# A change to a kernel

A Trainium2 kernel in Tile. Each change is traced through the code before it is run; then its result is given, and at the end why.

## The inputs

From the reference program:

~~~python
D_MODEL = 1024
BATCH = 1
SEQ = 512
DEPTH = 2
N_META = 16
D_MIX = D_MODEL
D_CONV = D_MIX // 2
CONV_WIDTH = 31
N_HEADS = 8
HEAD_DIM = 64
D_ATTN = N_HEADS * HEAD_DIM
N_IDX_HEADS = 8
IDX_DIM = 64
TOPK_MAX = 256
ROPE_THETA = 10000.0
Q_BLOCK = 64
POS_BLOCK = 128
LN_EPS = 1e-5
IDX_SCALE = IDX_DIM ** -0.5
IDX_W_SCALE = N_IDX_HEADS ** -0.5
DEEPNORM_ALPHA = (2.0 * DEPTH) ** 0.25
DEEPNORM_BETA = (8.0 * DEPTH) ** -0.25
IN_SIZES = [D_CONV, D_CONV, D_CONV, D_ATTN, D_ATTN, D_ATTN, D_ATTN,
            N_IDX_HEADS * IDX_DIM, IDX_DIM, N_IDX_HEADS]
D_IN = sum(IN_SIZES)
IN_SPLITS = [sum(IN_SIZES[:i + 1]) for i in range(len(IN_SIZES) - 1)]
DEPTH_2 = 1
ATT_HEADS = 8
ATT_KV_HEADS = 2
ATT_HEAD_DIM = 64
ATT_GROUP = ATT_HEADS // ATT_KV_HEADS
ATT_Q_DIM = ATT_HEADS * ATT_HEAD_DIM
ATT_KV_DIM = ATT_KV_HEADS * ATT_HEAD_DIM
WINDOW = 128
ATT_BLOCK = 128
ROPE_DIM = ATT_HEAD_DIM // 4
ROPE_THETA_2 = 500000.0
GLA_HEADS = 4
GLA_KEY_DIM = D_MODEL // 2
EPS = 1e-6
def setup_inputs(seed=0):
    out = dict(first_inputs(seed))
    for name, value in second_inputs(seed + 1).items():
        if name != "x":
            out[name + "_2"] = value
    return out
def setup_inputs(seed=0):
    import zlib
    import numpy as np
    out = dict(_drawn_inputs(seed))
    spreads = {}
    factors = {'conv_b': 8.0,
     'conv_ln_g': 8.0,
     'conv_ln_b': 8.0,
     'post_ln_g': 2.948,
     'post_ln_b': 2.848,
     'attn_sink_2': 64.0,
     'norm_ple_2': 10.952,
     'gla_gate_up_fwd_2': 4.27,
     'gla_gate_bias_fwd_2': 2.753,
     'gla_gate_up_bwd_2': 5.565,
     'gla_gate_bias_bwd_2': 2.76,
     'gla_norm_2': 4.999,
     'norm_ffn_2': 3.688}
    for name, (base, spread) in spreads.items():
        noise = np.random.default_rng([zlib.crc32(name.encode()), seed]).standard_normal(out[name].shape)
        drawn = base * np.exp(spread * noise) if base else spread * noise
        out[name] = __import__('jax').numpy.asarray(drawn.astype(out[name].dtype))
    for name, factor in factors.items():
        out[name] = (out[name] * factor).astype(out[name].dtype)
    return out
~~~

## The kernel

This version passes the check below. Parts that the changes do not touch are left out, as marked.

~~~python
import contextlib
import itertools
import math
import numpy as np
import concourse.bass as bass
import concourse.tile as tile
from concourse import mybir
F32 = mybir.dt.float32
F32R = mybir.dt.float32r
I32 = mybir.dt.int32
U32 = mybir.dt.uint32
BF16 = mybir.dt.bfloat16
# ... lines 13 to 15 left out
PSUM = bass.MemoryType.PSUM
DRAM = bass.MemoryType.DRAM
D = 1024
S = 512
NM = 16
L = S + NM
KT = D // 128
# ... lines 23 to 26 left out
BIG = 1e30
NEG_MARK = -3e38
WCOL = dict(a=0, g=512, zc=1024, q=1536, k=2048, v=2560, za=3072, qi=3584, kiwi=4096)
def constants():
# ... lines 31 to 38 left out
    fill = np.zeros((128, L), f)
    fill[:, L - 128:] = np.where(c <= p, 0.0, -BIG)
    base = np.eye(128, dtype=f)
    c1 = np.concatenate([cosT, sinT, fill, fill - f(BIG)], 1)
# ... lines 43 to 52 left out
    same = (p // 64) == (c // 64)
    tri_f = np.where(same & (p <= c), 1.0 / 16, 0).astype(f)
    tri_b = np.where(same & (p >= c), 1.0 / 16, 0).astype(f)
    after = np.where(p > c, 1, 0).astype(f)
    wm = np.concatenate([np.where(c >= p, 0, -BIG), np.zeros((128, 128)), np.where(c <= p, 0, -BIG)], 1)
    c2 = np.concatenate([perm, tri_f, tri_b, after, wm, invc[:, None], sgn[:, None]], 1)
    c3 = np.concatenate([np.tile(np.arange(512), (128, 1)), 128 * np.arange(4)[None, :] + p], 1)
    return dict(c_base=base.astype(f), c_1=np.ascontiguousarray(c1, dtype=f), c_2=np.ascontiguousarray(c2, dtype=f),
                c_3=np.ascontiguousarray(c3, dtype=f))
class Net:
    def __init__(self, tc, I, out, dbg=None, upto=99):
# ... lines 64 to 71 stand in the diff
        self.pos = 0
    def levels(self, *names):
        base = max([self.tc.cur_priority] + list(getattr(self, "prio", {}).values()))
        self.prio = {n: base + 20000 * k for k, n in enumerate(names)}
        self.cur = None
    @contextlib.contextmanager
    def lvl(self, name):
        old = self.cur
        self.go(name)
        yield
        self.go(old)
    def go(self, name):
        if self.cur is not None:
            self.prio[self.cur] = self.tc.cur_priority
        self.tc.cur_priority = self.prio[name]
        self.cur = name
    def sb(self, shape, name, tag=None, bufs=None, dt=F32):
        kw = {}
        if bufs is not None:
            kw["bufs"] = bufs
        return self.pool.tile(shape, dt, name=name, tag=tag or name, **kw)
    def ps(self, shape, name="s", tag="s", bufs=4):
        return self.psum.tile(shape, F32, name=name, tag=tag, bufs=bufs)
    def dump(self, name, ap):
        if self.dbg is not None and name in self.dbg:
            self.nc.sync.dma_start(self.dbg[name], ap)
    def bg(self, n):
        for _ in range(min(n, len(self.bgq) - self.pos)):
# ... lines 100 to 102 left out
    def load_w(self, w2d, c0, n, kt=KT, half=False):
        with self.lvl("w"):
            raw = self.sb([128, kt, n], "raw", bufs=3)
            wv = w2d.rearrange("(t p) c -> p t c", p=128)[:, :, c0:c0 + n]
            if half:
                self.nc.sync.dma_start(raw[:, 0:kt // 2], wv[:, kt // 2:])
                self.nc.sync.dma_start(raw[:, kt // 2:], wv[:, 0:kt // 2])
            else:
                self.nc.sync.dma_start(raw, wv)
        return raw
    def split_w(self, raw_view, kt=KT, m=128):
        nc = self.nc
        with self.lvl("w"):
            wh = self.sb([128, kt, m], "wh", bufs=3, dt=F32R)
            wl = self.sb([128, kt, m], "wl", bufs=3, dt=F32R)
            nc.scalar.copy(wh, raw_view)
            nc.vector.tensor_sub(wl, raw_view, wh.bitcast(F32))
        return wh, wl
    def proj(self, w, m, x, kt, segs):
        nc = self.nc
        wh, wl = w
        xh, xl = x
        n = segs[0][1] - segs[0][0]
        ps = self.ps([128, len(segs), 512], "pp", "pp", 2)
# ... lines 127 to 133 left out
    def proj_tiles(self, w2d, c0, ncol, x, kt, segs, half=False):
        for cc in range(0, ncol, 256):
            n = min(256, ncol - cc)
            raw = self.load_w(w2d, c0 + cc, n, kt, half)
# ... lines 138 to 140 left out
    def hilo(self, hi, lo, src):
        self.nc.scalar.copy(hi, src)
        self.nc.vector.tensor_sub(lo, src, hi.bitcast(F32))
    def transposes_to(self, xh, xl, col, src, rows=128):
        nc = self.nc
        for g in range(2):
            ps = self.ps([128, 4, 128], "tp")
# ... lines 148 to 152 left out
    def rope(self, ps, out, cos, sin, rows=128):
# ... lines 154 to 165 left out
        nc.scalar.activation(tmp, x, AF.Tanh, scale=0.5)
# ... lines 167 to 172 left out
    def layer(self, l):
        nc, I = self.nc, self.I
# ... lines 175 to 177 left out
        T = L - q0
# ... lines 179 to 206 left out
        cv = self.sb([128, 4, T], "cv")
# ... lines 208 to 214 left out
        def p_ag(c):
            self.go("ag")
            ps = []
            for n in ("a", "g"):
                raw = self.load_w(w_in, WCOL[n] + 128 * c, 128)
                ps.append(self.proj(self.split_w(raw), 128, hT, KT, fsegs))
            th = self.sb([128, L], "th", "rl", 3)
# ... lines 222 to 229 left out
        def p_idx():
            self.go("idx")
            raw = self.load_w(w_in, WCOL["kiwi"], 72)
# ... lines 233 to 243 left out
            for e, ps in self.proj_tiles(w_in, WCOL["qi"], 512, hT, KT, ((NM, L),)):
                self.rope(ps, qiT[:, e, :], C[:, NM:], SN[:, NM:])
        accs = [self.sb([128, NM + 128 * (i + 1) + 4], "acc", f"acc{i}") for i in range(4)]
        def scores(i):
# ... lines 248 to 263 left out
            for x0 in range(0, 4, hb):
# ... lines 265 to 269 left out
                for p in range(2):
                    rl = self.sb([128, hb, mw], "rl", bufs=3)
# ... lines 272 to 280 left out
        def topk(i):
# ... lines 282 to 296 left out
        qk = self.sb([128, 2, 4, L], "qk")
        qT, kT = qk[:, 0], qk[:, 1]
        v = self.sb([128, 4, 512], "v")
        vM = self.sb([NM, 512], "vM")
# ... lines 301 to 316 left out
                pt = self.ps([128, 4, 128], "tp")
# ... lines 318 to 328 left out
        def attn_meta():
            sm = self.sb([NM, 8, NM], "smm", "up")
# ... lines 331 to 338 left out
            mx = self.sb([NM, 8], "mxm")
# ... lines 340 to 357 left out
        def attn(i):
# ... lines 359 to 369 left out
            mx = self.sb([128, 2, 4], "mx", bufs=2)
# ... lines 371 to 378 left out
            def pv(p, x0, sm):
                pt = self.ps([128, 4, 128], "tp")
# ... lines 381 to 384 left out
                pT = self.sb([128, 4, 128], "pT", bufs=4)
# ... lines 386 to 393 left out
            for x0 in range(0, 4, hb):
# ... lines 395 to 401 left out
                for p in range(2):
                    xs = slice(x0, x0 + hb)
                    sm = big[:, 2 * ((x0 // hb) % 2) + p, :hb * mw].rearrange("p (x k) -> p x k", x=hb)
# ... lines 405 to 426 left out
            for p in range(2):
                pt = self.ps([128, 4, 128], "tp")
                for x in range(4):
                    nc.tensor.transpose(pt[:NM, x, :], smm[:, p, x, :], self.ident)
                pT = self.sb([128, 4, 128], "pT", bufs=4)
# ... lines 432 to 441 left out
        szc = self.sb([128, 4, T], "szc")
# ... lines 443 to 446 left out
        def p_za():
            self.go("rest")
            for e, ps in self.proj_tiles(w_in, WCOL["za"], 512, hT, KT, qsegs):
                tmp = self.sb([128, T], "th", "rl", 3)
                self.silu2(seg(sza[:, e, :]), ps, seg(tmp))
        def p_zc():
            self.go("rest")
            for e, ps in self.proj_tiles(w_in, WCOL["zc"], 512, hT, KT, qsegs):
                tmp = self.sb([128, T], "th", "rl", 3)
                self.silu2(seg(szc[:, e, :]), ps, seg(tmp))
        phases = dict(ag0=lambda: p_ag(0), ag1=lambda: p_ag(1), ag2=lambda: p_ag(2), ag3=lambda: p_ag(3), idx=p_idx, sc=p_scores, topk=p_topk, k=p_k, q=p_q, v=p_v, att=p_att, za=p_za, zc=p_zc)
        for n in self.seq:
            phases[n]()
        self.go("tail")
# ... lines 461 to 466 left out
        for t in range(nt):
            ps = self.ps([128, 512], "tp")
            for c in range(4):
                nc.tensor.transpose(ps[:tw, c * 128:(c + 1) * 128], cv[:, c, t * tw:(t + 1) * tw], self.ident)
            x = self.sb([128, 512], "xct", "pT" if t < 4 else "rl", 4 if t < 4 else 3)
            nc.scalar.copy(x[:tw], ps[:tw])
            nc.vector.bn_stats(cst[:tw, t, :], ps[:tw])
            nc.vector.bn_aggr(cmv[:tw, t, :], cst[:tw, t, :])
            xt.append(x)
# ... lines 476 to 480 left out
        for c in range(4):
            pr = self.ps([128, ns, 512], "pp", "pp", 2)[:, :, :T // ns]
            for t in range(nt):
                nc.tensor.transpose(pr[:, t // per, (t % per) * tw:(t % per + 1) * tw], xt[t][:tw, c * 128:(c + 1) * 128],
                                    self.ident[:tw, :tw])
            nc.scalar.activation(seg(cv[:, c, :]), pr, AF.Identity, scale=cvec[:, c, 32:33], bias=cvec[:, c, 33:34])
            th = self.sb([128, T], "th", "rl", 3)
            self.silu2(cv[:, c, :], cv[:, c, :], th)
            nc.vector.scalar_tensor_tensor(cv[:, c, :], cv[:, c, :], 0.25, szc[:, c, :], op0=ALU.mult, op1=ALU.mult)
        yc = [self.sb([128, 4, T], n, t, dt=F32R) for n, t in (("ych", "u"), ("ycl", "szc"))]
        for c in range(4):
            self.hilo(yc[0][:, c, :], yc[1][:, c, :], cv[:, c, :])
        ya = [self.sb([128, 4, T], n, "sm", 2, dt=F32R) for n in ("yah", "yal")]
        for col, r, src in rows_out:
            pt = self.ps([128, 4, 128], "tp")
            for k in range(4):
                nc.tensor.transpose(pt[:, k, :r], src[:r, k * 128:(k + 1) * 128], self.ident[:r, :r])
            yt = self.sb([128, 4, 128], "yt", "pT", 4)
# ... lines 499 to 504 stand in the diff
            zM = self.sb([NM, D], "zM")
            stM = self.sb([NM, 8, 6], "stM", "up")
        for e, ps in self.proj_tiles(w_out, 0, D, y, KT, fsegs if q0 == 0 else ((0, S),), half=True):
            ot = self.sb([128, T], "ot", "rl", 3)
            for k in range(2):
                nc.vector.scalar_tensor_tensor(seg(ot), seg(hT[k][:, e, q0:].bitcast(F32)), ALPHA, ps if k == 0 else seg(ot),
                                               op0=ALU.mult, op1=ALU.add)
            ec = slice(e * 128, (e + 1) * 128)
            pt = self.ps([128, 4, 128], "tp")
            for i in range(4):
                c0 = NM - q0 + 128 * i
                nc.tensor.transpose(pt[:, i, :], ot[:, c0:c0 + 128], self.ident)
            nc.scalar.copy(z[:, :, ec], pt)
            for i in range(4):
                nc.vector.bn_stats(st[:, i, e, :], z[:, i, ec])
            if l == 0:
                pm = self.ps([NM, 128], "pm")
                nc.tensor.transpose(pm, ot[:, 0:NM], self.ident)
                nc.scalar.copy(zM[:, ec], pm)
                nc.vector.bn_stats(stM[:, e, :], zM[:, ec])
# ... lines 525 to 533 left out
        if l == 0:
            nc.vector.tensor_scalar(zM, zM, sc[:NM, 4, 0:1], sc[:NM, 4, 1:2], op0=ALU.mult, op1=ALU.add)
        for i in range(4):
            if i % 2 == 0:
                nc.vector.tensor_scalar(z[:, i, :], z[:, i, :], sc[:, i, 0:1], sc[:, i, 1:2], op0=ALU.mult, op1=ALU.add)
            else:
                nc.scalar.activation(z[:, i, :], z[:, i, :], AF.Identity, scale=sc[:, i, 0:1], bias=sc[:, i, 1:2])
        if l == 0:
# ... lines 542 to 545 left out
            for e in range(KT):
                nc.tensor.transpose(pm[:, e, :], zM[:, e * 128:(e + 1) * 128], self.ident[:NM, :NM])
            tm = self.sb([128, KT, NM], "tm", "rl", 3)
            nc.vector.tensor_tensor(tm, pm, gv[:, :, None].to_broadcast([128, KT, NM]), op=ALU.mult)
            nc.vector.tensor_tensor(tm, tm, bv[:, :, None].to_broadcast([128, KT, NM]), op=ALU.add)
            self.hilo(nh[:, :, 0:NM], nl[:, :, 0:NM], tm)
            for e in range(KT):
                pt = self.ps([128, 4, 128], "tp")
                for i in range(4):
                    nc.tensor.transpose(pt[:, i, :], z[:, i, e * 128:(e + 1) * 128], self.ident)
                ptf = pt.rearrange("p a b -> p (a b)")
                nc.scalar.activation(nh[:, e, NM:], ptf, AF.Identity, scale=gv[:, e:e + 1], bias=bv[:, e:e + 1])
                tt = self.sb([128, S], "tt", "rl", 3)
# ... lines 559 to 564 stand in the diff
        nc.scalar.activation(dst, src, AF.Square, accum_out=ss)
        nc.vector.tensor_scalar(ss, ss, 1.0 / D, 1e-6, op0=ALU.mult, op1=ALU.add)
        nc.scalar.activation(ss, ss, AF.Sqrt)
        nc.vector.reciprocal(ss, ss)
        nc.vector.scalar_tensor_tensor(dst, src, ss, gain, op0=ALU.mult, op1=ALU.mult)
    def to_tokens(self, ps, evac):
        nc = self.nc
        t = self.sb([128, S], "tt", "rl", 3)
        nc.scalar.copy(t, ps[:, 0, :])
        pt = self.ps([128, 4, 128], "tp")
        for i in range(4):
            nc.tensor.transpose(pt[:, i, :], t[:, 128 * i:128 * (i + 1)], self.ident)
        evac(pt)
    def rope2_tables(self):
# ... lines 579 to 581 left out
        pi = self.sb([128, S], "pi", "rl", 3, dt=I32)
        nc.sync.dma_start(pi, self.bcast(self.I["positions_2"], 128))
        ang = self.sb([128, S], "ang", "pT", 4)
        nc.vector.tensor_copy(ang, pi)
        nc.vector.tensor_scalar(ang, ang, inv, None, op0=ALU.mult)
        k = self.sb([128, S], "kk", "pT", 4)
        magic = 1.5 * 2.0 ** 23
        nc.vector.tensor_scalar(k, ang, 1.0 / (2 * math.pi), magic, op0=ALU.mult, op1=ALU.add)
        nc.vector.tensor_scalar(k, k, magic, None, op0=ALU.subtract)
        c_1 = 6.28125
        c_2 = float(np.float32(np.round((2 * math.pi - c_1) * 2 ** 20) / 2 ** 20))
        c_3 = 2 * math.pi - c_1 - c_2
# ... lines 594 to 600 left out
        nc.vector.tensor_scalar(ang, ang, math.pi / 2, None, op0=ALU.add)
        nc.vector.tensor_scalar(k, ang, math.pi, -2 * math.pi, op0=ALU.is_gt, op1=ALU.mult)
# ... lines 603 to 605 left out
    def rope2(self, ps, out):
        nc = self.nc
        t = self.sb([128, S], "tt", "rl", 3)
        nc.scalar.copy(t, ps[:, 0, :])
        pr = self.ps([128, S], "prot")
        nc.tensor.matmul(pr, self.c2[:, 0:128], t, start=True, stop=True)
        t1 = self.sb([128, S], "t1", "rl", 3)
        nc.vector.tensor_mul(t1, t, self.cs2[:, 0, :])
        nc.vector.tensor_mul(t, pr, self.cs2[:, 1, :])
        nc.vector.tensor_add(out, t1, t)
    def window_attn(self, n):
# ... lines 617 to 624 left out
        mx = self.sb([128, 2, 4], "mx", bufs=2)
        nm = self.sb([128, 2, 4], "mi", bufs=2)
        ssum = self.sb([128, 8], "ssum", bufs=2)
        sms = [self.sb([128, 4, w], "sm", bufs=2) for _ in range(2)]
# ... lines 629 to 652 left out
        for p in range(2):
            for j in range(b0, b1 + 1):
                pt = self.ps([128, 4, 128], "tp")
                for x in range(4):
                    nc.tensor.transpose(pt[:, x, :], sms[p][:, x, 128 * (j - b0):128 * (j - b0 + 1)], self.ident)
                pT = self.sb([128, 4, 128], "pT", bufs=4)
# ... lines 659 to 663 left out
        ya = self.sb([128, 8, 64], "ya", "ya", 2)
        nc.vector.tensor_tensor(ya, po, ssum[:, :, None].to_broadcast([128, 8, 64]), op=ALU.mult)
        pt = self.ps([128, 4, 128], "tp")
# ... lines 667 to 676 left out
        for _ in range(n):
            next(g, None)
    def gla_fwd(self, i):
        nc = self.nc
        tri = (self.c2[:, 128:256], self.c2[:, 256:384])
        after = self.c2[:, 384:512]
# ... lines 683 to 694 left out
        for d in range(2):
            pb = self.ps([128, 4, 128], "pb")
# ... lines 697 to 739 left out
        po = self.ps([128, 2, 512], "pp", "pp", 2)
# ... lines 741 to 753 left out
    def gla_state(self, d, i, st, new, first):
        nc = self.nc
        pst = self.ps([128, 2, 512], "pp", "pp", 2)
# ... lines 757 to 759 left out
        for h in range(4):
            o = pst[:, h // 2, (h % 2) * 256:(h % 2) * 256 + 256]
            if first:
                nc.scalar.copy(st[:, new, h, :], o)
# ... lines 764 to 766 left out
    def gla_norm(self, i, o):
        nc = self.nc
        ss = self.sb([128, 4], "gss", bufs=2)
# ... lines 770 to 776 left out
        nc.vector.tensor_tensor(ov, ov, ss[:, :, None].to_broadcast([128, 4, 256]), op=ALU.mult)
        nc.sync.dma_start(self.onorm[128 * i:128 * (i + 1)], o)
    def gla_bwd(self):
        nc = self.nc
        sbk = self.sb([128, 2, 4, 256], "sb_", "qi")
        for i in (2, 1, 0):
            op = self.sb([128, 1024], "op", "ya", 2)
# ... lines 784 to 786 left out
            po = self.ps([128, 2, 512], "pp", "pp", 2)
# ... lines 788 to 793 left out
            yield
    def second_block(self):
        nc, I = self.nc, self.I
        w_in = I["w_in_2"][0]
        self.levels("w", "crit", "main", "fill")
        self.go("main")
        seg = ((0, S),)
        self.h1d = self.dram.tile([KT, 128, S], F32, name="h1d")
# ... lines 802 to 808 stand in the diff
        nc.scalar.dma_start(self.sink, self.bcast(I["attn_sink_2"], 128))
        gw = self.sb([16, 128], "gw", "rl", 3)
        for k, n in enumerate(("norm_mix_2", "norm_ffn_2")):
            nc.scalar.dma_start(gw[8 * k:8 * k + 8], I[n].rearrange("o (t p) -> (o t) p", p=128))
        pg = self.ps([128, 2, KT], "pgw")
        nc.tensor.transpose(pg.rearrange("p a b -> p (a b)"), gw, self.ident[:16, :16])
        self.gains = self.sb([128, 2, KT], "gains")
        nc.vector.tensor_copy(self.gains, pg)
        mean = self.sb([128, 1], "mean")
        nc.vector.memset(mean, 1.0 / D)
        h = [self.sb([128, 4, S], "h1", "sm", 2) for _ in range(2)]
        pss = self.ps([128, S], "pss")
        for e in range(KT):
            pt = self.ps([128, 4, 128], "tp")
            for i in range(4):
                nc.tensor.transpose(pt[:, i, :], self.z[:, i, e * 128:(e + 1) * 128], self.ident)
            he = h[e // 4][:, e % 4, :]
            nc.scalar.activation(he, pt.rearrange("p a b -> p (a b)"), AF.Identity, scale=self.lnv[:, 0, e:e + 1],
                                 bias=self.lnv[:, 1, e:e + 1])
            nc.sync.dma_start(self.h1d[e], he)
            sq = self.sb([128, S], "sq", "rl", 3)
            nc.vector.tensor_mul(sq, he, he)
            nc.tensor.matmul(pss, mean.to_broadcast([128, 128]), sq, start=(e == 0), stop=(e == KT - 1))
        rs = self.sb([128, S], "rs2", "pT", 4)
        self.rstd(rs, pss, 1e-6)
        xT = (self.sb([128, KT, S], "xTh", "xh", dt=F32R), self.sb([128, KT, S], "xTl", "xl", dt=F32R))
        for e in range(KT):
            he = h[e // 4][:, e % 4, :]
            nc.vector.scalar_tensor_tensor(he, he, self.gains[:, 0, e:e + 1], rs, op0=ALU.mult, op1=ALU.mult)
            self.hilo(xT[0][:, e, :], xT[1][:, e, :], he)
        self.rope2_tables()
        raw = self.load_w(w_in, 512, 256)
        self.k2 = self.sb([128, S], "k2", "kiT")
        self.v2 = self.sb([128, 4, 128], "v2", "vM")
        self.q2 = self.sb([128, 4, S], "q2", "qi")
        self.rope2(self.proj(self.split_w(raw[:, :, 0:128]), 128, xT, KT, seg), self.k2)
        self.to_tokens(self.proj(self.split_w(raw[:, :, 128:256]), 128, xT, KT, seg), lambda pt: nc.scalar.copy(self.v2, pt))
        wq = w_in[:, 0:512].rearrange("(t p) (k c) -> p t k c", p=128, k=2)
        for j in range(2):
            raw = self.sb([128, KT, 2, 128], "raw", bufs=3)
            for k in range(2):
                nc.sync.dma_start(raw[:, :, k, :], wq[:, :, k, 128 * j:128 * j + 128])
            for x in range(2):
                wh = self.sb([128, KT, 2, 64], "wh", bufs=3, dt=F32R)
                wl = self.sb([128, KT, 2, 64], "wl", bufs=3, dt=F32R)
                nc.scalar.copy(wh, raw[:, :, :, 64 * x:64 * x + 64])
                nc.vector.tensor_sub(wl, raw[:, :, :, 64 * x:64 * x + 64], wh.bitcast(F32))
                w = (wh.rearrange("p t k c -> p t (k c)"), wl.rearrange("p t k c -> p t (k c)"))
                self.rope2(self.proj(w, 128, xT, KT, seg), self.q2[:, 2 * j + x, :])
        self.at = self.sb([128, 2, 4, S], "at", "qk", dt=F32R)
        self.dump("q2", self.q2)
        self.dump("k2", self.k2)
        att = self.steps(*[self.window_attn(n) for n in range(4)])
        raw = self.sb([128, KT, 48], "raw", bufs=3)
# ... lines 863 to 866 left out
        ps = self.proj(self.split_w(raw, m=48), 48, xT, KT, seg)
# ... lines 868 to 876 left out
        for e, ps in self.proj_tiles(w_in, 1280, 512, xT, KT, seg):
            nc.scalar.copy(self.gk[:, e, :], ps[:, 0, :])
            self.pull(att, 2)
        self.gv = [self.sb([128, 2, D], "gv0", "szc"), self.sb([128, 2, D], "gv1", "v")]
        for e, ps in self.proj_tiles(w_in, 1792, 1024, xT, KT, seg):
            def ev(pt, e=e):
                for k in range(2):
                    nc.scalar.copy(self.gv[k][:, :, e * 128:(e + 1) * 128], pt[:, 2 * k:2 * k + 2, :])
            self.to_tokens(ps, ev)
            self.pull(att, 4)
        self.gq = self.sb([128, 4, S], "gq", "u")
        for e, ps in self.proj_tiles(w_in, 768, 512, xT, KT, seg):
            nc.scalar.activation(self.gq[:, e, :], ps[:, 0, :], AF.Copy, scale=128 ** -0.5)
            self.pull(att, 4)
        self.pull(att, 1000)
        self.dump("at", self.at.bitcast(F32))
        self.dec, self.ke = {}, {}
        self.qsb = [self.sb([128, 2, 4, 3, 64], "qsb", "sm", 2) for _ in range(2)]
        self.sf = self.sb([128, 2, 4, 256], "sf", "qi")
        gla = self.steps(*[self.gla_fwd(i) for i in range(4)], self.gla_bwd())
        gnw = self.sb([8, 128], "gnw", "rl", 3)
        nc.scalar.dma_start(gnw, I["gla_norm_2"].rearrange("o (t p) -> (o t) p", p=128))
        pg = self.ps([128, 8], "pgn")
        nc.tensor.transpose(pg, gnw, self.ident[:8, :8])
        gn = self.sb([128, 8], "gn")
        nc.vector.tensor_scalar(gn, pg, 0.5, None, op0=ALU.mult)
        at = (lambda t: self.at[:, 0, t, :], lambda t: self.at[:, 1, t, :])
        ga = self.proj_tiles(w_in, 3872, 1024, xT, KT, seg)
        ya = self.proj_tiles(I["w_branch_attn_2"][0], 0, 1024, at, 4, seg)
        self.pull(gla, 2)
        for e in range(8):
            _, pg = next(ga)
            th = self.sb([128, S], "th", "rl", 3)
            nc.scalar.activation(th, pg[:, 0, :], AF.Tanh, scale=0.5)
            _, py = next(ya)
            nc.vector.scalar_tensor_tensor(th, th, 1.0, py[:, 0, :], op0=ALU.add, op1=ALU.mult)
            nc.sync.dma_start(self.m1d[e], th)
            self.pull(gla, 2)
        self.pull(gla, 1000)
        yg = [[self.sb([128, 4, S], "yg", t, dt=F32R) for t in ts] for ts in (("u", "cv"), ("szc", "qi"))]
        for e, ps in self.proj_tiles(w_in, 2816, 1024, xT, KT, seg):
            ot = self.sb([128, 4, 128], "ot", "pT", 4)
            nc.sync.dma_start(ot, self.onorm.rearrange("(i p) d -> p i d", p=128)[:, :, e * 128:(e + 1) * 128])
            th = self.sb([128, S], "th", "rl", 3)
            sg = self.sb([128, S], "sg", "rl", 3)
            self.silu2(sg, ps[:, 0, :], th)
            pt = self.ps([128, 4, 128], "tp")
            for i in range(4):
                nc.tensor.transpose(pt[:, i, :], ot[:, i, :], self.ident)
            yt = self.sb([128, S], "yt", "rl", 3)
            nc.vector.scalar_tensor_tensor(yt, pt.rearrange("p i t -> p (i t)"), gn[:, e:e + 1], sg, op0=ALU.mult, op1=ALU.mult)
            self.hilo(yg[0][e // 4][:, e % 4, :], yg[1][e // 4][:, e % 4, :], yt)
# ... lines 929 to 936 stand in the diff
            m1 = self.sb([128, S], "m1", "pT", 4)
            nc.sync.dma_start(m1, self.m1d[e])
            _, pg = next(ga)
            th = self.sb([128, S], "th", "rl", 3)
            nc.scalar.activation(th, pg[:, 0, :], AF.Tanh, scale=0.5)
# ... lines 942 to 950 stand in the diff
        NE, CAP = 16, 2 * S // 16
        wr = self.sb([128, KT, NE], "wr", "up")
        nc.scalar.dma_start(wr, I["w_router_2"][0].rearrange("(t p) e -> p t e", p=128))
        nc.vector.tensor_tensor(wr, wr, self.gains[:, 1, :, None].to_broadcast([128, KT, NE]), op=ALU.mult)
# ... lines 955 to 963 stand in the diff
            r = self.sb([128, S], "res", "pT", 4)
            nc.sync.dma_start(r, self.h1d[e])
            nc.vector.tensor_add(r, r, ps[:, 0, :])
            nc.tensor.matmul(pl, wr[:, e, :], r, start=(e == 0), stop=(e == KT - 1))
# ... lines 968 to 974 stand in the diff
        if self.upto < 3:
            return
        self.go("crit")
        lt = self.sb([NE, S], "lt", "acc2")
        nc.scalar.copy(lt, pl)
        mv = self.sb([128, 4, 2], "mv2")
        for i in range(4):
            nc.vector.bn_aggr(mv[:, i, :], st[:, i])
        r2 = self.sb([128, 4], "r2")
        nc.vector.tensor_mul(r2, mv[:, :, 0], mv[:, :, 0])
        nc.vector.tensor_add(r2, r2, mv[:, :, 1])
        self.rstd(r2, r2, 1e-6)
        pl = self.ps([128, 4, NE], "plog")
        for i in range(4):
            nc.tensor.transpose(pl[:, i, :], lt[:, 128 * i:128 * (i + 1)], self.ident[:NE, :NE])
        af = self.sb([128, 4, NE], "af", "taps")
        am = self.sb([128, 4], "am")
        nc.vector.tensor_tensor(af, pl, r2[:, :, None].to_broadcast([128, 4, NE]), op=ALU.mult)
        nc.vector.tensor_reduce(am, af, axis=AX.X, op=ALU.max)
        nc.vector.tensor_tensor(af, af, am[:, :, None].to_broadcast([128, 4, NE]), op=ALU.subtract)
        nc.scalar.activation(af, af, AF.Exp)
        nc.vector.tensor_reduce(am, af, axis=AX.X, op=ALU.add)
        nc.vector.reciprocal(am, am)
        nc.vector.tensor_tensor(af, af, am[:, :, None].to_broadcast([128, 4, NE]), op=ALU.mult)
# ... lines 999 to 1005 stand in the diff
        idx = self.sb([NE, CAP], "idx", "cvec", dt=U32)
        idf = self.sb([NE, 2, CAP], "idf", "acc0")
        for r in range(CAP // 8):
            v8 = vals[:, 0, 8 * r:8 * r + 8]
            nc.vector.max(v8, affT)
            nc.vector.max_index(idx[:, 8 * r:8 * r + 8], v8, affT)
            if r < CAP // 8 - 1:
                nc.vector.match_replace(affT, v8, affT, -1.0)
        nc.vector.tensor_copy(idf[:, 0, :], idx)
        nc.vector.tensor_copy(idf[:, 1, :], idx)
        nc.vector.tensor_scalar(vals[:, 1, :], vals[:, 0, :], 0.5, None, op0=ALU.mult)
        nc.vector.tensor_copy(vals[:, 0, :], vals[:, 1, :])
        self.dump("idx", idf[:, 0, :])
        self.dump("vals", vals[:, 0, :])
        pc = self.ps([128, 2, NE], "pcol")
        nc.tensor.transpose(pc[:, 0, :], idf.rearrange("p a b -> p (a b)"), self.ident[:NE, :NE])
        nc.tensor.transpose(pc[:, 1, :], vals.rearrange("p a b -> p (a b)"), self.ident[:NE, :NE])
        col = self.sb([128, 2, NE], "col")
        nc.vector.tensor_copy(col, pc)
# ... lines 1025 to 1090 stand in the diff
            xf = self.sb([128, len(NAT_T), 128], "xf", ("acc1", "acc2")[j % 2])
            for g in range(2):
                pt = self.ps([128, 4, 128], "tp")
                for k in range(4):
                    e = 4 * g + k
                    nc.tensor.transpose(pt[:, k, :], st["xr"][:, e * 128:(e + 1) * 128], self.ident)
                ptv = pt.rearrange("p t (e c) -> p t e c", e=2)
                self.hilo(xg[:, 4 * g:4 * g + 4, :, 0, :], xg[:, 4 * g:4 * g + 4, :, 1, :], ptv)
                for n, t in enumerate(NAT_T):
                    if t // 4 == g:
                        nc.scalar.copy(xf[:, n, :], pt[:, t % 4, :])
            xgs[j], xfs[j] = xg, xf
        def post_gate(e, ps):
            gl = self.sb([64, D], "glo", "cv")
            nc.scalar.copy(v2(gl), ps[64:128])
            nc.vector.tensor_add(v2(gl), v2(gl), ps[0:64])
            gates[e] = gl
        def post_silu(e):
            th = self.sb([64, D], "th", "zM")
            self.silu2(gates[e], gates[e], th)
        def post_up(e, ps):
            ul = self.sb([64, D], "ulo", "zM")
            nc.scalar.copy(v2(ul), ps[64:128])
# ... lines 1114 to 1117 left out
            for t in range(KT):
                nc.tensor.transpose(ph[:, t, :], gl[:, t * 128:(t + 1) * 128], self.ident[:64, :64])
            hid = self.sb([128, KT, 2, 64], "hid", "ya", 2, dt=F32R)
            self.hilo(hid[:, :, 0, :], hid[:, :, 1, :], ph)
            hf = self.sb([128, len(NAT_T), 64], "hf", "rm", 2)
            for n, t in enumerate(NAT_T):
                nc.scalar.copy(hf[:, n, :], ph[:, t, :])
            hids[e], hfs[e] = hid, hf
        def post_down(e, ps):
            q = e % 2
            if q == 0:
                Ys[e // 2] = (self.sb([128, 2, 2, 512], "Yh", "c1", dt=F32R),
                              [self.sb([128, 512], "Yl", "pT", 4, dt=F32R) for _ in range(2)])
            Yh, Yl = Ys[e // 2]
            nc.scalar.activation(Yh[:, q], ps, AF.Copy, scale=col[:, 1, e:e + 1])
            for s in range(2):
                nc.vector.scalar_tensor_tensor(Yl[s][64 * q:64 * q + 64], ps[0:64, s, :], col[0:64, 1, e:e + 1],
                                               Yh[0:64, q, s, :].bitcast(F32), op0=ALU.mult, op1=ALU.subtract)
        ohts = {}
        def scat_init(j):
            ohts[j] = []
            for cidx in (col[:, 0, 2 * j:2 * j + 1], col[:, 0, 2 * j + 1:2 * j + 2], pcolp[:, j:j + 1]):
                t = self.sb([128, S], "oht", "rl", 3, dt=F32R)
                nc.vector.tensor_scalar(t, iota, cidx, None, op0=ALU.is_equal)
                ohts[j].append(t)
        def scat(j, i, s):
            Yh, Yl = Ys[j]
            ps = self.ps([128, 512], "psc")
            for k, (a, b) in enumerate(zip(ohts[j], (Yh[:, 0, s], Yh[:, 1, s], Yl[s]))):
# ... lines 1147 to 1150 left out
        for e in range(1, NE):
            streams += [("g", e), ("d", e - 1), ("u", e)]
        streams.append(("d", NE - 1))
        start = {st: 8 * k for k, st in enumerate(streams)}
        for j in range(NE // 2):
            st = {}
            at_step(max(start["g", 2 * j] - 22, 0), gather_rows, j, st)
            at_step(max(start["g", 2 * j] - 18, 0), gather_cols, j, st)
        step = 0
        names = {"g": "w_exp_gate_2", "u": "w_exp_up_2", "d": "w_exp_down_2"}
        def run_tasks(k):
            while True:
                due = sorted(t for t in tasks if t[0] <= k)
                if not due:
# ... lines 1165 to 1173 stand in the diff
            wv = I[names[kind]][0, e].rearrange("(t p) f -> p t f", p=128)
            ps = None
            for t in range(KT):
                run_tasks(step + (3 if kind == "d" and e not in hids else 0))
                if t % 2 == 0:
                    raw = chunk(wv[:, t:t + 2, :])
                if ps is None:
                    ps = self.ps([128, 2, 512], "pp", "pp", 2)
                if t in NAT[kind]:
                    n = NAT_T.index(t)
                    lhs = hfs[e][:, n, :] if kind == "d" else xfs[e // 2][:, n, 64 * (e % 2):64 * (e % 2) + 64]
                    for s in range(2):
                        nc.tensor.matmul(ps[0:64, s, :], lhs, raw[:, t % 2, s * 512:(s + 1) * 512], start=False, stop=False)
                else:
                    wh = self.sb([128, D], "wh", bufs=3, dt=F32R)
                    wl = self.sb([128, D], "wl", bufs=3, dt=F32R)
                    self.hilo(wh, wl, raw[:, t % 2, :])
                    lhs = (hids[e][:, t] if kind == "d" else xgs[e // 2][:, t, e % 2]).rearrange("p k c -> p (k c)")
                    for pi, w in enumerate((wh, wl)):
                        for s in range(2):
                            nc.tensor.matmul(ps[:, s, :], lhs, w[:, s * 512:(s + 1) * 512],
                                             start=(t == 0 and pi == 0), stop=(t == KT - 1 and pi == 1))
# ... lines 1196 to 1208 left out
        wv = I["w_ple_gate_2"][0].rearrange("(t p) f -> p t f", p=128)
        wp = []
        for t in range(0, KT, 2):
            raw = chunk(wv[:, t:t + 2, :])
            two = {0: "qk", 2: "xl"}.get(t)
            if two:
                both = self.sb([128, 2, 2, D], "wp", two, dt=F32R)
            for k in range(2):
                w = both[:, k] if two else self.sb([128, 2, D], "wp", ("v", "cv", "sm", "sm")[t + k - 4], 2 if t == 6 else 1, dt=F32R)
                self.hilo(w[:, 0], w[:, 1], raw[:, k, :])
# ... lines 1219 to 1251 stand in the diff
        self.hT = (self.sb([128, KT, L], "hTh", "xh", dt=F32R), self.sb([128, KT, L], "hTl", "xl", dt=F32R))
    def first_block(self):
        nc, I = self.nc, self.I
        self.ident = self.sb([128, 128], "base")
        nc.sync.dma_start(self.ident, I["c_base"])
        z = self.sb([128, 4, D], "z", "qk")
        zM = self.sb([NM, D], "zM")
        nc.sync.dma_start(zM, I["meta_tokens"])
        for i in range(4):
            nc.sync.dma_start(z[:, i, :], I["x"][0, 128 * i:128 * (i + 1), :])
        self.c1 = self.sb([128, 4, L], "c1")
        nc.scalar.dma_start(self.c1, I["c_1"].rearrange("p (a b) -> p a b", a=4))
        self.new_hT()
        self.transposes_to(*self.hT, 0, zM, NM)
        for i in range(4):
            self.transposes_to(*self.hT, NM + 128 * i, z[:, i, :])
        for l in range(2):
            self.cur = None
            self.layer(l)
    def build(self):
        tc = self.tc
        with tc.tile_pool(name="sb", bufs=1) as self.pool, tc.tile_pool(name="ps", bufs=1, space=PSUM) as self.psum, \
                tc.tile_pool(name="dr", bufs=1, space=DRAM) as self.dram:
# ... lines 1275 to 1277 left out
def kernel(**inputs):
# ... lines 1279 to 1282 left out
    arrays, I = {}, {}
    for name, a in list(inputs.items()) + list(constants().items()):
        a = np.ascontiguousarray(a)
        arrays[f"in_{name}"] = a
        I[name] = nc.dram_tensor(f"in_{name}", a.shape, mybir.dt.from_np(a.dtype), kind="ExternalInput").ap()
    out = nc.dram_tensor("out_0", (1, S, D), F32, kind="ExternalOutput").ap()
    with _tile.TileContext(nc) as tc:
        Net(tc, I, out).build()
    r = _run(nc, [arrays], core_ids=[0])
    return r.results[0]["out_0"]
~~~

## The check

Each version is built for the chip and then run in the instruction-level simulator with its race detector on. The run must end, and the outputs must be finite and agree with the reference within bounds. A version can fail by a data race, a semaphore race, a deadlock, NaN or inf, wrong values, a read of memory that it has not written, or a refusal by the build. The simulator fills memory that was never written with NaN and refuses most reads of bytes that still belong to an earlier tile. Tile gives a tile its slot at its first write; tiles of one tag take their slots in the order in which the code first writes them, while other ready work may be reordered; a deadlock over slots is found when the kernel is built. The race detector takes semaphore waits and drains, with what follows from them, as order. Queue order serves between TensorE's matmuls and transposes, except in the row-tile case below; on another engine it does not order a compute instruction's write after an earlier compute instruction's read, whatever the distance. It also counts as data races, when nothing orders them, two engines on one PSUM bank and 32-partition quadrant, reads included; two matmuls from different row tiles of one tiling mode into one bank and quadrant; and two Pool instructions in which different Q7 cores both read or both write the same 16 partitions, the cores being counted from each operand's start partition. A wait on an engine's compute instruction covers its earlier compute instructions. Most reads of SBUF or PSUM bytes last written under another tensor's name are refused, padding included.

## Change 1, to the kernel above

~~~diff
--- before.py
+++ after.py
@@ -64,8 +64,8 @@
         self.tc, self.nc, self.I, self.out, self.dbg = tc, tc.nc, I, out, dbg
         self.upto = upto
         self.bgq = []
-        self.order = ("w", "idx", "tail", "att", "proj", "ag", "topk", "rest", "conv")
-        self.early = ("cv", "sm", "raw", "u", "raw", "szc", "raw", "qi")
+        self.order = ("w", "idx", "tail", "att", "proj", "ag", "topk", "rest", "conv", "fill")
+        self.early = ("cv", "sm", "raw", "u", "raw", "szc", "raw", "qi", "v")
         self.tseq = (1, 2, 3, 0)
         self.seq = ("idx", "sc", "k", "q", "v", "topk", "ag0", "ag1", "ag2", "ag3", "att", "za", "zc")
         self.cur = None
@@ -499,6 +499,8 @@
             nc.vector.tensor_mul(yt[:, :, :r], pt[:, :, :r], sza[:, :, col:col + r])
             self.hilo(ya[0][:, :, col:col + r], ya[1][:, :, col:col + r], yt[:, :, :r])
         y = tuple((lambda t, k=k: ya[k][:, t, :] if t < 4 else yc[k][:, t - 4, :]) for k in range(2))
+        if l == 1:
+            self.embedding_product()
         z = self.sb([128, 4, D], "z", "qk")
         st = self.sb([128, 4, 8, 6], "st")
         if l == 0:
@@ -559,6 +561,35 @@
                 nc.vector.tensor_scalar(tt, ptf, gv[:, e:e + 1], bv[:, e:e + 1], op0=ALU.mult, op1=ALU.add)
                 nc.vector.tensor_sub(nl[:, e, NM:], tt, nh[:, e, NM:].bitcast(F32))
         self.z, self.lnv = z, lnv
+    def embedding_product(self):
+        nc, I = self.nc, self.I
+        old = self.cur
+        self.go("fill")
+        self.pled = self.dram.tile([S, D], F32, name="pled")
+        pt_ = self.sb([128, 4, 256], "ptok", "zM")
+        nc.scalar.dma_start(pt_, I["p_2"][0, 0].rearrange("(i p) d -> p i d", p=128))
+        pT = self.sb([128, 2, 2, S], "pTT", "v", dt=F32R)
+        for t in range(2):
+            ps = self.ps([128, 4, 128], "tp")
+            for i in range(4):
+                nc.tensor.transpose(ps[:, i, :], pt_[:, i, t * 128:(t + 1) * 128], self.ident)
+            self.hilo(pT[:, 0, t, :], pT[:, 1, t, :], ps.rearrange("p a b -> p (a b)"))
+        raw = self.load_w(I["w_ple_2"][0], 0, D, 2)
+        w = [self.sb([128, 2, D], "wple", t, dt=F32R) for t in ("cv", "qi")]
+        for t in range(2):
+            self.hilo(w[t][:, 0], w[t][:, 1], raw[:, t, :])
+        for i in range(4):
+            tk = slice(128 * i, 128 * (i + 1))
+            for s in range(2):
+                ps = self.ps([128, 512], "pple")
+                for t in range(2):
+                    for pi, (a, b) in enumerate(((0, 0), (0, 1), (1, 0))):
+                        nc.tensor.matmul(ps, pT[:, a, t, tk], w[t][:, b, s * 512:(s + 1) * 512], start=(t == 0 and pi == 0),
+                                         stop=(t == 1 and pi == 2))
+                pe = self.sb([128, 512], "pe", "rl", 3)
+                nc.scalar.copy(pe, ps)
+                nc.sync.dma_start(self.pled[tk, s * 512:(s + 1) * 512], pe)
+        self.go(old)
     def rms(self, dst, src, gain):
         nc = self.nc
         ss = self.sb([128, 1], "ss", bufs=2)
@@ -802,7 +833,6 @@
         self.m1d = self.dram.tile([8, 128, S], F32, name="m1d")
         self.opart = [self.dram.tile([128, D], F32, name=f"opart{i}") for i in range(3)]
         self.onorm = self.dram.tile([S, D], F32, name="onorm")
-        self.pled = self.dram.tile([S, D], F32, name="pled")
         self.c2 = self.sb([128, 898], "c2", "c1")
         nc.scalar.dma_start(self.c2, I["c_2"])
         self.sink = self.sb([128, 8], "sink")
@@ -929,8 +959,8 @@
         ygx = (lambda t: yg[0][t // 4][:, t % 4, :], lambda t: yg[1][t // 4][:, t % 4, :])
         for k in range(2):
             self.dump(f"yg{k}", yg[k][0].bitcast(F32))
-        mh = self.sb([128, KT, S], "mh", "qk", dt=F32R)
-        ml = [self.sb([128, 4, S], "ml", "sm", 2, dt=F32R) for _ in range(2)]
+        mh = [self.sb([128, 4, S], "mh", "sm", 2, dt=F32R) for _ in range(2)]
+        ml = [self.sb([128, 4, S], "ml", t, dt=F32R) for t in ("c1", "v")]
         ga = self.proj_tiles(w_in, 4896, 1024, xT, KT, seg)
         ya = self.proj_tiles(I["w_branch_gla_2"][0], 0, 1024, ygx, KT, seg)
         for e in range(8):
@@ -942,9 +972,10 @@
             _, py = next(ya)
             nc.vector.scalar_tensor_tensor(th, th, 1.0, py[:, 0, :], op0=ALU.add, op1=ALU.mult)
             nc.vector.tensor_add(th, th, m1)
-            nc.scalar.activation(mh[:, e, :], th, AF.Copy, scale=0.5)
-            nc.vector.scalar_tensor_tensor(ml[e // 4][:, e % 4, :], th, 0.5, mh[:, e, :].bitcast(F32), op0=ALU.mult, op1=ALU.subtract)
-        mx = (lambda t: mh[:, t, :], lambda t: ml[t // 4][:, t % 4, :])
+            hi = mh[e // 4][:, e % 4, :]
+            nc.scalar.activation(hi, th, AF.Copy, scale=0.5)
+            nc.vector.scalar_tensor_tensor(ml[e // 4][:, e % 4, :], th, 0.5, hi.bitcast(F32), op0=ALU.mult, op1=ALU.subtract)
+        mx = (lambda t: mh[t // 4][:, t % 4, :], lambda t: ml[t // 4][:, t % 4, :])
         self.experts(mx)
     def experts(self, mx):
         nc, I = self.nc, self.I
@@ -955,9 +986,12 @@
         c3 = self.sb([128, 516], "c3", "kiT")
         nc.scalar.dma_start(c3, I["c_3"])
         iota, tokid = c3[:, 0:512], c3[:, 512:516]
-        g2 = self.sb([128, D], "g2", "zM")
-        nc.scalar.dma_start(g2, self.bcast(I["norm_ffn_2"], 128))
+        g2 = [self.sb([128, 512], "g2", t) for t in ("vM", "acc3")]
+        for s in range(2):
+            nc.scalar.dma_start(g2[s], self.bcast(I["norm_ffn_2"][:, s * 512:(s + 1) * 512], 128))
         z = self.sb([128, 4, D], "z1", "xh")
+        zh = self.sb([128, 2, 4, 512], "zh", "xl", dt=F32R)
+        zl = self.sb([128, 2, 4, 512], "zl", "qk", dt=F32R)
         pl = self.ps([NE, S], "plog")
         st = self.sb([128, 4, 8, 6], "st")
         for e, ps in self.proj_tiles(I["w_out_2"][0], 0, D, mx, KT, ((0, S),)):
@@ -968,7 +1002,9 @@
             pt = self.ps([128, 4, 128], "tp")
             for i in range(4):
                 nc.tensor.transpose(pt[:, i, :], r[:, 128 * i:128 * (i + 1)], self.ident)
-            nc.scalar.copy(z[:, :, e * 128:(e + 1) * 128], pt)
+            ec, hc = slice(e * 128, (e + 1) * 128), (slice(None), slice(None), slice(e % 4 * 128, (e % 4 + 1) * 128))
+            nc.scalar.copy(z[:, :, ec], pt)
+            self.hilo(zh[:, e // 4][hc], zl[:, e // 4][hc], pt)
             for i in range(4):
                 nc.vector.bn_stats(st[:, i, e, :], pt[:, i, :])
         self.dump("b2h1", z)
@@ -999,7 +1035,7 @@
         pa = self.ps([NE, 4, 128], "paff")
         for i in range(4):
             nc.tensor.transpose(pa[:, i, :], af[:, i, :], self.ident)
-        affT = self.sb([NE, S], "affT", "acc3")
+        affT = self.sb([NE, S], "affT", "rl", 3)
         nc.vector.tensor_copy(affT, pa.rearrange("p a b -> p (a b)"))
         self.dump("affT", affT)
         vals = self.sb([NE, 2, CAP], "vals", "rm", 2)
@@ -1025,66 +1061,37 @@
         pcolp = self.sb([128, NE // 2], "colp")
         nc.vector.tensor_copy(pcolp[0:64], col[0:64, 0, 0::2])
         nc.vector.tensor_copy(pcolp[64:128], col[64:128, 0, 1::2])
-        pb = self.ps([128, 2, 512], "pp", "pp", 2)
-        for e in range(NE):
-            nc.tensor.matmul(pb[:, e // 8, (e % 8) * 64:(e % 8) * 64 + 64], self.ident[0:NE, e:e + 1].to_broadcast([NE, 128]),
-                             idf[:, 0, :], start=True, stop=True)
-        idxb = self.sb([128, NE * CAP], "idxb", "v")
-        nc.scalar.copy(idxb.rearrange("p (a b) -> p a b", a=2), pb)
-        self.go("main")
-        xn = [self.sb([128, 4, D], n, t, dt=F32R) for n, t in (("xnh", "xl"), ("xnl", "qk"))]
-        for i in range(4):
-            x = self.sb([128, D], "xn", "ya", 2)
-            nc.vector.scalar_tensor_tensor(x, z[:, i, :], r2[:, i:i + 1], g2, op0=ALU.mult, op1=ALU.mult)
-            self.hilo(xn[0][:, i, :], xn[1][:, i, :], x)
-        self.go("fill")
-        pt_ = self.sb([128, 4, 256], "ptok", "cv")
-        nc.scalar.dma_start(pt_, I["p_2"][0, 0].rearrange("(i p) d -> p i d", p=128))
-        pT = self.sb([128, 2, 2, S], "pTT", "c1", dt=F32R)
-        for t in range(2):
-            ps = self.ps([128, 4, 128], "tp")
-            for i in range(4):
-                nc.tensor.transpose(ps[:, i, :], pt_[:, i, t * 128:(t + 1) * 128], self.ident)
-            self.hilo(pT[:, 0, t, :], pT[:, 1, t, :], ps.rearrange("p a b -> p (a b)"))
-        raw = self.load_w(I["w_ple_2"][0], 0, D, 2)
-        w = []
-        for t in range(2):
-            wh = self.sb([128, D], "wh", bufs=3, dt=F32R)
-            wl = self.sb([128, D], "wl", bufs=3, dt=F32R)
-            self.hilo(wh, wl, raw[:, t, :])
-            w.append((wh, wl))
-        for i in range(4):
-            tk = slice(128 * i, 128 * (i + 1))
-            ps = self.ps([128, 2, 512], "pp", "pp", 2)
-            for t in range(2):
-                for pi, (a, b) in enumerate(((0, 0), (0, 1), (1, 0))):
-                    for s in range(2):
-                        nc.tensor.matmul(ps[:, s, :], pT[:, a, t, tk], w[t][b][:, s * 512:(s + 1) * 512],
-                                         start=(t == 0 and pi == 0), stop=(t == 1 and pi == 2))
-            pe = self.sb([128, D], "pe", "ya", 2)
-            nc.scalar.copy(pe.rearrange("p (a b) -> p a b", a=2), ps)
-            nc.sync.dma_start(self.pled[tk], pe)
         self.go("main")
         NAT = {"g": (2, 5), "u": (2, 5), "d": (2, 5)}
         NAT_T = (2, 5)
         v2 = lambda t: t.rearrange("p (a b) -> p a b", a=2)
         xgs, xfs, hids, hfs, gates, Ys = {}, {}, {}, {}, {}, {}
         tasks, order = [], itertools.count()
-        ctags = itertools.chain(self.early, itertools.cycle(("raw", "u", "raw", "szc", "raw", "qi")))
+        ctags = itertools.chain(self.early, itertools.cycle(("raw", "u", "raw", "szc", "raw", "qi", "v")))
         def at_step(k, f, *args):
             tasks.append((k, next(order), f, args))
         def gather_rows(j, st):
+            pb = self.ps([128, 128], "pidb")
+            for k in range(2):
+                e = 2 * j + k
+                nc.tensor.matmul(pb[:, 64 * k:64 * k + 64], self.ident[0:NE, e:e + 1].to_broadcast([NE, 128]), idf[:, 0, :],
+                                 start=True, stop=True)
             oh = self.sb([128, 4, 128], "oh", "up", dt=F32R)
             for i in range(4):
-                nc.vector.tensor_scalar(oh[:, i, :], idxb[:, j * 128:(j + 1) * 128], tokid[:, i:i + 1], None, op0=ALU.is_equal)
+                nc.vector.tensor_scalar(oh[:, i, :], pb, tokid[:, i:i + 1], None, op0=ALU.is_equal)
+            pr = self.ps([128, 1], "pidb")
+            for i in range(4):
+                nc.tensor.matmul(pr, oh[:, i, :].bitcast(F32), r2[:, i:i + 1], start=(i == 0), stop=(i == 3))
+            rg = self.sb([128, 1], "rg", bufs=2)
+            nc.vector.tensor_copy(rg, pr)
             xr = self.sb([128, D], "xr", "ya", 2)
             for s in range(2):
                 ps = self.ps([128, 512], "pgat")
                 for i in range(4):
                     for k in range(2):
-                        nc.tensor.matmul(ps, oh[:, i, :], xn[k][:, i, s * 512:(s + 1) * 512], start=(i == 0 and k == 0),
+                        nc.tensor.matmul(ps, oh[:, i, :], (zh, zl)[k][:, s, i, :], start=(i == 0 and k == 0),
                                          stop=(i == 3 and k == 1))
-                nc.scalar.copy(xr[:, s * 512:(s + 1) * 512], ps)
+                nc.vector.scalar_tensor_tensor(xr[:, s * 512:(s + 1) * 512], ps, rg, g2[s], op0=ALU.mult, op1=ALU.mult)
             st["xr"] = xr
         def gather_cols(j, st):
             xg = self.sb([128, KT, 2, 2, CAP], "xg", "sm", 2, dt=F32R)
@@ -1165,9 +1172,11 @@
                     return
                 tasks.remove(due[0])
                 due[0][2](*due[0][3])
+        def slot():
+            tag = next(ctags)
+            return self.sb([128, 2, D], "rawe", tag, {"raw": 3, "sm": 2}.get(tag, 1))
         def chunk(src):
-            tag = next(ctags)
-            raw = self.sb([128, 2, D], "rawe", tag, {"raw": 3, "sm": 2}.get(tag, 1))
+            raw = slot()
             nc.sync.dma_start(raw, src)
             return raw
         for kind, e in streams:
@@ -1219,33 +1228,43 @@
                 wp.append(w)
         run_tasks(10 ** 9)
         self.dump("b2h2", z)
-        g3 = self.sb([128, D], "g3", "c1")
+        gg = slot()
+        g3, g4 = gg[:, 0, :], gg[:, 1, :]
+        gf = I["norm_final_2"]
         nc.scalar.dma_start(g3, self.bcast(I["norm_ple_2"], 128))
+        nc.scalar.dma_start(g4, bass.AP(tensor=gf.tensor, offset=gf.offset, ap=[[0, 128], [1, D]]))
         pes = []
         for i in range(0, 4, 2):
             pes.append(chunk(self.pled[128 * i:128 * (i + 2)].rearrange("(i p) d -> p i d", p=128)))
-        g4 = self.sb([128, D], "g4", "zM")
-        gf = I["norm_final_2"]
-        nc.scalar.dma_start(g4, bass.AP(tensor=gf.tensor, offset=gf.offset, ap=[[0, 128], [1, D]]))
-        for i in range(4):
-            zi, pe = z[:, i, :], pes[i // 2][:, i % 2, :]
+        xs = []
+        def gate_in(i):
             x = self.sb([128, D], "xn", "ya", 2)
-            self.rms(x, zi, g3)
+            self.rms(x, z[:, i, :], g3)
             xh = self.sb([128, KT, 128], "xh", "wh", 3, dt=F32R)
             xl = self.sb([128, KT, 128], "xl", "wl", 3, dt=F32R)
             self.transposes_to(xh, xl, 0, x)
+            xs.append((xh, xl))
+        def gate_out(i):
+            zi, pe = z[:, i, :], pes[i // 2][:, i % 2, :]
+            xh, xl = xs[i]
             ps = self.ps([128, 2, 512], "pp", "pp", 2)
             for t in range(KT):
                 for pi, (a, w) in enumerate(((xh, 0), (xl, 0), (xh, 1))):
                     for k in range(2):
                         nc.tensor.matmul(ps[:, k, :], a[:, t, :], wp[t][:, w, k * 512:(k + 1) * 512], start=(t == 0 and pi == 0),
                                          stop=(t == KT - 1 and pi == 2))
-            th = self.sb([128, D], "th", "ya", 2)
+            th = self.sb([128, D], "th", "zM" if i % 2 else "c1")
             nc.scalar.activation(v2(th), ps, AF.Tanh, scale=0.5)
             nc.vector.scalar_tensor_tensor(pe, th, 1.0, pe, op0=ALU.add, op1=ALU.mult)
             nc.vector.scalar_tensor_tensor(zi, pe, 0.5, zi, op0=ALU.mult, op1=ALU.add)
             self.rms(pe, zi, g4)
             nc.sync.dma_start(self.out[0, 128 * i:128 * (i + 1), :], pe)
+        gate_in(0)
+        gate_in(1)
+        for i in range(4):
+            if i < 2:
+                gate_in(i + 2)
+            gate_out(i)
     def bcast(self, ap, n):
         return bass.AP(tensor=ap.tensor, offset=ap.offset, ap=[[0, n]] + [list(x) for x in ap.ap[1:]])
     def new_hT(self):
~~~

### Trace

1. The hunks, in order.
 - `order` gains "fill"; `early` gains a ninth tag, "v".
 - At `l == 1` the layer calls `embedding_product()`, which uses tags zM, v, raw, cv, qi, rl, PSUM tag "s" and DRAM `pled`.
 - The `pled` allocation moves out of `second_block`.
 - `mh` becomes two tiles on "sm"; `ml` moves to "c1" and "v".
 - `g2` becomes two halves on vM and acc3; `zh` is on xl, `zl` on qk, filled per column tile.
 - `affT` moves to "rl".
 - `idxb`, `xn` and the old embedding product go; `ctags` cycles over seven tags.
 - `gather_rows` builds `pb` and `pr` in PSUM, adds `rg`, and scales on VectorE.
 - `slot()` is split out of `chunk`.
 - The ending puts `g3` and `g4` in one slot, splits the loop into `gate_in` and `gate_out`, and moves `th` to c1/zM.

2. Embedding product. Does each tag hold it? `ptok` is 4*256*4 = 4096 bytes, as `zM` is. `pTT` is 2*2*512*4 = 8192 bytes, as `v` is. `wple` is 8192 bytes, against `cv` at 8192 in layer 1 and the q2-sized "qi". The last printed read of `cv`, `self.hilo(yc[0]...`, comes earlier in the code. `pple` uses the default tag "s", one bank of 2 KiB. Each group runs six matmuls, with start only at t=0, pi=0. GpSimd touches no PSUM. `pled` is written by all eight DMAs, rows 0..511 and both halves, before the later chunk reads it under the same name. This closes.

3. `mh` and `ml`. `h1` held the two "sm" slots, then `sms`, then `qsb`; `self.pull(gla, 1000)` ends the GLA before `mh` is written. `c2` on "c1" is read by `gla_fwd`, which is also finished, and `gv1` on "v" goes with it. 4*512*4 = 8192 bytes fits the 8448-byte c1. Column tiles 0..3 go to index 0 and 4..7 to index 1, matching the `mx` lambdas.

4. `zh`/`zl` and the gather. For e=5, `hc` is columns 128..255 and the half is 1; `hilo` copies into `zh[:, 1]` in the shape [128,4,128] of `pt`. `xT` on "xl" is last read by the generator `ga`, which precedes this loop; `at` on "qk" is read by the attention branch projection, also earlier. `z` is on "xh", likewise read by `ga` earlier. In `gather_rows`, `pb` is 128 fp32 columns filled by two starts on disjoint columns, 0..63 and 64..127. Nothing accumulates across them, so the bit clearing that the Trainium skill's PSUM page describes for a first matmul costs nothing. `pr` sums one-hot columns against `r2` in fp32, giving each chosen token's scale; `rg` is its SBUF copy. The VectorE instruction then takes one PSUM tensor, `ps`, with `g2[s]` in SBUF, which is legal. The result is (hi+lo)*rstd*gain, the same as the old `xn` to rounding.

5. Chunk tags. The question is which tags the final `slot` and `chunk` calls receive. The loop calls `chunk` at t=0,2,4,6, four per stream. The printed `start` keys and the loop over e=1..15 (45 streams), the last ("d", 15), and g and u of expert 0, which the `start["g", 2 * j]` lookups and the d work need, make 48 streams. That is 192 chunks, numbers 0..191. `early` covers 0..8; number n≥9 takes cycle index (n-9) mod 7 of raw,u,raw,szc,raw,qi,v.
 - First trips: 0 cv, 1 sm, 8 v, 9 raw.
 - Middle: 100 has 91 mod 7 = 0, raw.
 - Ple gate chunks 192..195: indices 1,2,3,4, so u, raw, szc, raw.
 - `gg = slot()` is 196: 187 mod 7 = 5, so qi.
 - `pes[0]` is 197: index 6, so v. `pes[1]` is 198: index 0, raw.

6. Who holds "v" then? For t=4, k=0, `("v", "cv", "sm", "sm")[t + k - 4]` is "v" with one buffer, so `wp[4]` lives there, first written before `pes[0]`. Its readers are the matmuls `wp[t][:, w, ...]` of every `gate_out`, up to i=3. So the DMA into `pes[0]` needs the release of `wp[4]`, hence the matmuls of `gate_out(3)`. With the old lists the same numbers gave, from (n-8) mod 6, raw for 196 and szc for 197, neither held by a `wp` tile.

7. Can `gate_out(3)` issue its matmuls without `pes[0]`? This need not be circular at once. The matmuls read only `xs[3]` and `wp`. PSUM "pp" has 2 buffers; the tanhs of 0 and 1 free them into `th` on c1 and zM, so tiles 2 and 3 could be placed. The "wh"/"wl" tags have 3 buffers, and the tiles of xs[0] go free after the matmuls of `gate_out(0)`. None of these tags blocks.

8. That leaves `ss`, from `rms`, with `bufs=2` and one tag. Code order of its tiles: gate_in(0), gate_in(1), gate_in(2), then `self.rms(pe, zi, g4)` of gate_out(0), then gate_in(3). The first write of the fourth `ss` is the Square activation with `accum_out=ss`, whose source `zi` comes from `scalar_tensor_tensor(zi, pe, 0.5, zi...)`, which needs `pe`, a view of `pes[0]`. Tiles of one tag are first written in code order, so the `ss` of gate_in(3) cannot precede it.

9. The ring closes. `pes[0]` waits for `wp[4]` to be released; that waits for the matmuls of gate_out(3); they wait for `xs[3]`; that waits for the fifth `ss`; that waits for the fourth; that waits for `pes[0]`. Reordering other ready work does not open it.

10. Remaining places. `gg` on qi follows only finished chunks. `affT` on rl is a short-lived 2048-byte tile. `th` on c1 follows the last `Yh`, and `run_tasks(10 ** 9)` has ended the scatter by then.

11. Weighing. The embedding product, the `mh`/`ml` placement and the gather close on their own lines. The seven-tag cycle puts `pes[0]` on a slot that `wp[4]` keeps through the last gate, and the order of `ss` turns that into a cycle on every schedule, which should be found while building. The unprinted start of `streams` is the only soft point in the count, and the 48 streams follow from its use. The forecast is a deadlock.

Verdict before the run: it deadlocks (chance of passing: 5 in 100).

### Result

The version deadlocked.

~~~text
DeadlockException: Deadlock detected!
Tile rawe_15215 (needed by I-15216, InstDMACopy from kernel.py::1180) is waiting for a slot of tag 'v' of pool 'sb' (bufs=1); all of that tag's slots are held by wp_15149.
Tile th_15480 (needed by I-15481, InstActivation from kernel.py::1257) is waiting for a slot of tag 'c1' of pool 'sb' (bufs=1); all of that tag's slots are held by th_15337.
If the tiles on a line above must be live at the same time, raise bufs= for their tag or give some of them another tag.
  line 1308, in kernel: with _tile.TileContext(nc) as tc:
~~~

## Trying a fix

Steps 5 to 9 found this ring: rawe_15215 is `pes[0]`, chunk 197 on 'v', and wp_15149 is `wp[4]`. The second line, th_15480 behind th_15337 on 'c1', follows from it. The ending's three slots need tags that no `wp` tile holds.

~~~diff
--- before.py
+++ after.py
@@ -1229,4 +1229,5 @@
         run_tasks(10 ** 9)
         self.dump("b2h2", z)
+        ctags = iter(("qi", "raw", "u"))
         gg = slot()
         g3, g4 = gg[:, 0, :], gg[:, 1, :]
~~~

`gg` stays on "qi"; `pes[0]` goes to "raw" and `pes[1]` to "u". Their earlier holders are weight chunks whose copies into `wp` need nothing from the gates, so `pe` arrives, the fourth `ss` is written and both "c1" tiles follow. The "v" slots of the expert streams stay. No tile or size is added. The remaining risk is a race or wrong value elsewhere that the build's deadlock hid, since this version has never run. Chance of passing: 87 in 100.

The patched version passed the check.

The pass confirms that `wp[4]` on "v" was what the ending waited for; it does not test the hunks singly, and the patched version was not run on a chip. The patch cures the fault, giving up only the rotation in the ending's three draws. "weight chunks whose copies into `wp`" is too narrow: chunk 191 on "raw" is copied into `wh` and `wl`. Retagging `wp[4]` was another place to mend.

## Why change 1 failed

The rule is the stated one: a tile takes its slot at its first write, and the tiles of one tag are first written in code order, so a slot whose release depends on its next tile never comes free. Before the change "v" was not in the rotation, so the ending's draws could not meet the `wp` tile there.

On a chip. The build stops while the instructions are being ordered, so no program exists and nothing reaches a chip.

The trace in hindsight. Steps 5, 6 and 8 decided it and hold. The count recounts as 45 + 3 = 48 streams and 192 chunks; of the three added, `("d", 15)` is printed, g and u of expert 0 rest on left-out lines, and the reported wait on "v" supports the total. Step 11 calls the start of `streams` the only soft point in the count, but lines 1196 to 1208 are left out too and could hold a draw. The trace did not forecast the second reported wait: step 7 sends the tanhs to c1 and zM, yet does not follow gate_out(2) back to c1, where gate_out(0) still has its `th`. The ring through `ss` fits the message but is not named there. The size given for `cv` in layer 1 rests on a left-out `q0`. Step 10's placements of `gg`, `affT` and `th` are kept by the patched version, which passed.

To carry over. When the tags of a rotating list of slots, or the number of draws from it, change, recount which tag each later draw gets, the draws outside the main loop too. Check that at least one slot of that tag comes free without the new tile: the last uses of its holder must not depend on the new tile through data, a slot or the first-write order of another tag.
